# A change to a kernel

A Trainium2 kernel in raw Bass. Each change is traced through the code before it is run; then its result is given, and at the end why.

## The inputs

From the reference program:

~~~python
D_MODEL = 2048
BATCH = 1
SEQ = 128
DEPTH = 2
DEC_BATCH = 1
DEC_SEQ = 128
PAST_LEN = 128
GRID_W = 64
HEAD_DIM = 64
BLK = 128
A_HEADS = 8
A_KV_HEADS = 2
A_GROUP = A_HEADS // A_KV_HEADS
WIN = 128
DIFF_HEADS = 4
DIFF_V_DIM = 2 * HEAD_DIM
NA_HEADS = 8
NA_ROWS = 8
NA_COLS = 16
F_GROUPS = 4
F_GROUP_W = 128
N_BRANCH = 4
BR_W = A_HEADS * HEAD_DIM
IN_W = A_HEADS * HEAD_DIM + 2 * A_KV_HEADS * HEAD_DIM + 2 * DIFF_HEADS * 2 * HEAD_DIM + DIFF_HEADS * DIFF_V_DIM + 3 * NA_HEADS * HEAD_DIM + F_GROUPS * F_GROUP_W
N_GROUPS = 4
EXP_PER_GROUP = 4
N_EXPERTS = N_GROUPS * EXP_PER_GROUP
TOP_K = 2
D_EXPERT = 256
ROPE_BASE = 10000.0
EPS = 1e-6
NEG = -1e30
kernel_name = 'hybrid_diffusion_prefix_trunk_step'
F32 = jnp.float32
_drawn_inputs = setup_inputs
def setup_inputs(seed: int = 0) -> dict:
    key = jax.random.key(seed)
    ks = iter(jax.random.split(key, 40))
    def nrm(shape, scale=1.0):
        return jax.random.normal(next(ks), shape, F32) * scale
    D = D_MODEL
    return {
        'x_prompt': nrm((BATCH, SEQ, D)),
        'x_sample': nrm((DEC_BATCH, DEC_SEQ, D)),
        'cache_attn_k': nrm((DEC_BATCH, DEPTH, PAST_LEN, A_KV_HEADS, HEAD_DIM)),
        'cache_attn_v': nrm((DEC_BATCH, DEPTH, PAST_LEN, A_KV_HEADS, HEAD_DIM)),
        'cache_diff_k': nrm((DEC_BATCH, DEPTH, PAST_LEN, DIFF_HEADS, 2, HEAD_DIM)),
        'cache_diff_v': nrm((DEC_BATCH, DEPTH, PAST_LEN, DIFF_HEADS, DIFF_V_DIM)),
        'cache_na_k': nrm((DEC_BATCH, DEPTH, PAST_LEN, NA_HEADS, HEAD_DIM)),
        'cache_na_v': nrm((DEC_BATCH, DEPTH, PAST_LEN, NA_HEADS, HEAD_DIM)),
        'c': nrm((DEC_BATCH, D)),
        'c_ctx': nrm((D,)),
        'w_mod': nrm((DEPTH, D, 6 * D), D ** -0.5),
        'b_mod': nrm((DEPTH, 6 * D), 0.01),
        'norm1_g': 1.0 + nrm((DEPTH, D), 0.05),
        'w_in': nrm((DEPTH, D, IN_W), D ** -0.5),
        'attn_sink': nrm((DEPTH, A_HEADS)),
        'diff_lambda': nrm((DEPTH, 4, HEAD_DIM), 0.1),
        'diff_sub_g': 1.0 + nrm((DEPTH, DIFF_V_DIM), 0.05),
        'na_rpb': nrm((DEPTH, NA_HEADS, 2 * NA_ROWS - 1, 2 * NA_COLS - 1), 0.1),
        'w_branch': nrm((DEPTH, N_BRANCH, BR_W, D), BR_W ** -0.5),
        'w_gate': nrm((DEPTH, D, N_BRANCH * D), D ** -0.5),
        'b_gate': nrm((DEPTH, N_BRANCH * D), 0.01),
        'w_out': nrm((DEPTH, D, D), D ** -0.5),
        'norm2_g': 1.0 + nrm((DEPTH, D), 0.05),
        'w_router_group': nrm((DEPTH, D, N_GROUPS), D ** -0.5),
        'b_router_group': nrm((DEPTH, N_GROUPS), 0.01),
        'w_router_expert': nrm((DEPTH, D, N_EXPERTS), D ** -0.5),
        'b_router_expert': nrm((DEPTH, N_EXPERTS), 0.01),
        'w_exp_gate': nrm((DEPTH, N_EXPERTS, D, D_EXPERT), D ** -0.5),
        'w_exp_up': nrm((DEPTH, N_EXPERTS, D, D_EXPERT), D ** -0.5),
        'w_exp_down': nrm((DEPTH, N_EXPERTS, D_EXPERT, D), D_EXPERT ** -0.5),
        'final_g': 1.0 + nrm((D,), 0.05),
    }
def setup_inputs(seed=0):
    import zlib
    import numpy as np
    out = dict(_drawn_inputs(seed))
    spreads = {}
    factors = {'b_gate': 3.48,
     'b_router_group': 3.093,
     'attn_sink': 8.0,
     'na_rpb': 2.879,
     'b_router_expert': 3.01}
    for name, (base, spread) in spreads.items():
        noise = np.random.default_rng([zlib.crc32(name.encode()), seed]).standard_normal(out[name].shape)
        drawn = base * np.exp(spread * noise) if base else spread * noise
        out[name] = __import__('jax').numpy.asarray(drawn.astype(out[name].dtype))
    for name, factor in factors.items():
        out[name] = (out[name] * factor).astype(out[name].dtype)
    return out
~~~

## The kernel

This version passes the check below. Parts that the changes do not touch are left out, as marked.

~~~python
import math
from contextlib import ExitStack
import numpy as np
import concourse.bass as bass
from concourse import mybir
F32 = mybir.dt.float32
F32R = mybir.dt.float32r
U32 = mybir.dt.uint32
I32 = mybir.dt.int32
ALU = mybir.AluOpType
ACT = mybir.ActivationFunctionType
AX = mybir.AxisListType
P = 128
TILES = 2
PROMPT, SAMPLE = 0, 1
COLS = 512
KB = 4
RAW_SLOTS = 4
SPLIT_SLOTS = 2
MOD_SLOTS = 4
HALF = 2
HALVES = KB // HALF
HD = 64
EPS = 1e-6
GRID_W = 64
NA_ROWS, NA_COLS = 8, 16
PAD_W = 128
def need(engine, semaphore, count):
    if not (isinstance(count, int) and count <= 0):
        engine.wait_ge(semaphore, count)
class Cursor:
    def __init__(self):
        self.at = {}
        self.loop = None
        self.first = False
    def next(self, name):
        k = self.at.get(name, 0)
        self.at[name] = k + 1
        if self.loop is None:
            return k
        register, first, start, rates = self.loop
        return (register - first) * rates.get(name, 0) + k
    def done(self, name):
        k = self.next(name)
        self.at[name] -= 1
        return k
    def parity(self, name, slots):
        return self.at.get(name, 0) % slots
    def rounds(self, engine, count, body, left_out=None):
        start = dict(self.at)
        self.first = True
        body(0)
        self.first = False
# ... lines 54 to 68 left out
def shape_constants():
# ... lines 70 to 76 left out
    fourier = np.concatenate([np.cos(w), np.sin(w)], 1).astype(np.float32)
    ident = np.eye(P, dtype=np.float32)
    back = t // GRID_W * GRID_W + GRID_W - 1 - t % GRID_W
# ... lines 80 to 90 left out
    which = np.tile(np.arange(16, dtype=np.float32), (P, 1))
# ... lines 92 to 97 left out
    places, at = {}, 0
# ... lines 99 to 102 left out
def trunk(nc, io, places, sizes):
    D = io["x_prompt"].shape[2]
    DEPTH = io["attn_sink"].shape[0]
    NK = D // P
    NE, DE, IN_W = sizes
    NCH = D // COLS
    MODS = 6 * D // COLS
# ... lines 110 to 122 stand in the diff
    AQ, AK, AV, BQ, BK, BV, CQ, CK, CV, FF = 0, 512, 640, 768, 1280, 1792, 2304, 2816, 3328, 3840
    IN_CHUNKS = IN_W // COLS
    IN_REST = IN_W - IN_CHUNKS * COLS
    GROUP_N = 4
    PER = NE // GROUP_N
# ... lines 128 to 133 left out
    with ExitStack() as ctx:
        spot = [(nc.sbuf_base + 31) // 32 * 32]
        def place(name, shape, dtype=F32, at=None):
            size = 4 * int(np.prod(shape[1:]))
            where = spot[0] if at is None else at
            t = nc.alloc_sbuf_tensor_at(name, shape, dtype, offset=where)
            if at is None:
                spot[0] += (size + 31) // 32 * 32
            return t
# ... lines 143 to 152 left out
        win_low = place("win_low", [P, NK, P], F32R, at=spot[0] - 8192)
        region = spot[0]
        br_high = place("br_high", [P, NK, TILES, P], F32R)
        br_low = place("br_low", [P, NK, TILES, P], F32R)
# ... lines 157 to 163 stand in the diff
        gate_row = place("gate_row", [P, TILES, D], at=mix)
        mixer_row = place("mixer_row", [P, TILES, D], at=region + 40960)
        merged_t_high = place("merged_t_high", [P, KB, TILES, P], F32R, at=region + 57344)
        merged_t_low = place("merged_t_low", [P, KB, TILES, P], F32R, at=region + 61440)
# ... lines 168 to 172 left out
        ones_at = spot[0] - 8192
        sig = place("sig", [P, TILES, COLS], at=spot[0] - 8192)
        prod = place("prod", [P, TILES, COLS], at=spot[0] - 4096)
        p_t = place("p_t", [P, 8, P])
# ... lines 177 to 188 stand in the diff
        gains = place("gains", [P, 2 * DEPTH, NK])
        scale_t = place("scale_t", [P, NK, TILES])
        cond = place("cond", [P, NK, 32])
        sub_g = place("sub_g", [P, DEPTH])
        sinks = place("sinks", [P, DEPTH, A_H])
        small = place("small", [P, 128])
        spans = place("spans", [P, 2, NE], I32, at=spot[0] - 256)
# ... lines 196 to 211 left out
        sum_sq, rstd = small[:, 0:2], small[:, 2:4]
        lam_sum, lam_exp, lam = small[:, 4:6], small[:, 6:8], small[:, 8:9]
        top = small[:, 16:24]
        neg_top = small[:, 24:32]
# ... lines 216 to 227 stand in the diff
        back_banks = (turn_banks, (banks[4], mod_bank))
        def sem(name):
            return ctx.enter_context(nc.semaphore(name))
        raw_in = [sem(f"raw_in{i}") for i in range(RAW_SLOTS)]
        high_ready, unit_used = sem("high_ready"), sem("unit_used")
# ... lines 233 to 238 stand in the diff
        pick_in, pick_ready, vectors_in = sem("pick_in"), sem("pick_ready"), sem("vectors_in")
        bg_in, bg_clear, bg_high, bg_ready = sem("bg_in"), sem("bg_clear"), sem("bg_high"), sem("bg_ready")
        squares, mean_ready, root_ready, normed_ready = sem("squares"), sem("mean_ready"), sem("root_ready"), sem("normed_ready")
        norm_turned, norm_full, norm_high, norm_low = sem("norm_turned"), sem("norm_full"), sem("norm_high"), sem("norm_low")
        roped = sem("roped")
        cache_a_in, cache_bc_in, hankel_in, lam_in_s, router_in = sem("cache_a_in"), sem("cache_bc_in"), sem("hankel_in"), sem("lam_in_s"), sem("router_in")
        lam_sum_ready, lam_exp_ready = sem("lam_sum_ready"), sem("lam_exp_ready")
        hankel_ready = sem("hankel_ready")
        f_first, f_copied, f_second = sem("f_first"), sem("f_copied"), sem("f_second")
        qk_turned, qk_ready = sem("qk_turned"), sem("qk_ready")
        scored, top_ready, exp_ready, weights_ready = sem("scored"), sem("top_ready"), sem("exp_ready"), sem("weights_ready")
        p_turned, p_ready, pv_done, out_high, out_low = sem("p_turned"), sem("p_ready"), sem("pv_done"), sem("out_high"), sem("out_low")
        sub_squares, sub_mean, sub_root, sub_ready, sub_turned = sem("sub_squares"), sem("sub_mean"), sem("sub_root"), sem("sub_ready"), sem("sub_turned")
        row_summed, row_ready = sem("row_summed"), sem("row_ready")
        merged_turned, merged_high, merged_low = sem("merged_turned"), sem("merged_high"), sem("merged_low")
        routed, route_top, route_exp, comb_ready = sem("routed"), sem("route_top"), sem("route_exp"), sem("comb_ready")
        gate_diag_ready, mixer_diag_ready = sem("gate_diag_ready"), sem("mixer_diag_ready")
        final_in, final_scaled, out_stored, cache_stored = sem("final_in"), sem("final_scaled"), sem("out_stored"), sem("cache_stored")
        x_ready = sem("x_ready")
        numbers_in, keys_ready, keys_spread, sort_ready = sem("numbers_in"), sem("keys_ready"), sem("keys_spread"), sem("sort_ready")
# ... lines 259 to 278 left out
        GROUPS = [(j, b, t, g) for j, (b, t) in enumerate(jobs()) for g in range(2)]
        NG = len(GROUPS)
# ... lines 281 to 289 left out
        def unit(name, i):
            return io[name][bass.ds(i, 1)].rearrange("a p (k n) -> p (a k) n", k=KB)
        block = ctx.enter_context(nc.Block())
        @block.sync
        def _(sp):
            at = Cursor()
            def load(src, width=COLS):
                slot = at.parity("unit", RAW_SLOTS)
                at.next("unit")
                need(sp, low_ready[slot], at.next(f"in{slot}") * HALVES)
                sp.dma_start(raw_w[:, slot, :, 0:width], src).then_inc(raw_in[slot], 16)
            def load_mod(l, c):
                for j in range(UPC):
# ... lines 303 to 308 stand in the diff
                    load_mod(l, c)
            sp.dma_start(const[:, :], io["const"]).then_inc(start_in, 16)
# ... lines 311 to 331 left out
            for l in range(DEPTH):
# ... lines 333 to 347 left out
                                         src).then_inc(hankel_in, 16)
                def w_in_pair(i):
# ... lines 350 to 357 stand in the diff
                def mixers():
                    beside = mod_stage(l, "fourier") + mod_stage(l, "attention")
                    load_mods(beside[:1])
                    sp.wait_ge(chunk_read, LAYER_CHUNKS * l + IN_CHUNKS + 1)
                    for name, a, n in (("new_attn_k", AK, 128), ("new_attn_v", AV, 128), ("new_diff_k", BK, 512),
                                       ("new_diff_v", BV, 512), ("new_na_k", CK, 512), ("new_na_v", CV, 512)):
# ... lines 364 to 370 stand in the diff
                    sp.dma_start(cache_bc[:, 1, :], io["cache_na_v"][0, l].rearrange("s h d -> s (h d)")).then_inc(cache_bc_in, 16)
                    load_mods(beside[early:])
                def gates(n):
# ... lines 374 to 379 stand in the diff
                                mixers()
                                sp.wait_ge(bg_clear, l + 1)
                            need(sp, bg_ready, r)
                            for row in (0, 32):
# ... lines 384 to 399 stand in the diff
                def routing():
                    sp.dma_start(numbers[:, :], io["numbers"]).then_inc(numbers_in, 16)
                    load_mods(mod_stage(l, "norm") + mod_stage(l, "turn back"))
                def experts(i):
                    for h in range(2):
                        for j in range(UPC):
                            slot = at.parity("unit", RAW_SLOTS)
                            at.next("unit")
                            need(sp, low_ready[slot], at.next(f"in{slot}") * HALVES)
                            sp.dma_start(raw_w[:, slot, :, :], unit("w_exp_gate_up", (i * 2 + h + l * NE) * UPC + j)).then_inc(raw_in[slot], 16)
# ... lines 410 to 424 left out
        def _(act):
            at = Cursor()
            def split_high(width=COLS):
                slot, part = at.parity("unit", RAW_SLOTS), at.parity("unit", SPLIT_SLOTS)
# ... lines 429 to 431 left out
                for h in range(HALVES):
                    need(act, unit_used, (u - SPLIT_SLOTS) * HALVES + h + 1)
                    ks = slice(h * HALF, (h + 1) * HALF)
                    act.activation(high_w[:, part, ks, 0:width], raw_w[:, slot, ks, 0:width], ACT.Copy).then_inc(high_ready, 1)
            def split_early(half):
                if half == 0:
                    act.wait_ge(raw_in[at.parity("unit", RAW_SLOTS)], at.done(f"in{at.parity('unit', RAW_SLOTS)}") * 16 + 16)
                slot, part, u = at.parity("unit", RAW_SLOTS), at.parity("unit", SPLIT_SLOTS), at.done("unit")
                act.wait_ge(unit_used, (u - SPLIT_SLOTS) * HALVES + half + 1)
                ks = slice(half * HALF, (half + 1) * HALF)
# ... lines 442 to 454 left out
            def norm():
# ... lines 456 to 466 left out
            for l in range(DEPTH):
# ... lines 468 to 675 left out
                def window_piece(j, first):
                    at.next("window")
                    if first is not None:
                        act.wait_ge(unit_used, (at.done("unit") - UPC + 1) * HALVES)
                        ks = slice(j * KB, (j + 1) * KB)
# ... lines 681 to 716 left out
                def sorted_out(pair, after):
                    n = at.next("sorted_out")
                    act.wait_ge(unit_used, (at.done("unit") - after) * HALVES)
# ... lines 720 to 736 left out
            act.wait_ge(added, NCH * DEPTH)
            root_mean_square()
# ... lines 739 to 745 stand in the diff
                    dve.wait_ge(high_ready, u * HALVES + h + 1)
# ... lines 747 to 752 stand in the diff
                ks = slice(half * HALF, (half + 1) * HALF)
                dve.tensor_tensor(low_w[:, part, ks, :], raw_w[:, slot, ks, :], high_w[:, part, ks, :].bitcast(F32),
                                  ALU.subtract).then_inc(low_ready[slot], 1)
                if half == HALVES - 1:
                    at.next("unit")
            def mod_copy():
                m = at.next("mod_copy")
                dve.wait_ge(mod_used, m * UPC + UPC)
                need(dve, mod_turned, m)
                dve.tensor_copy(mod_sums[:, :], mod_bank[:, :]).then_inc(mod_copied, 1)
            def mod_store(layer, c):
                m = at.next("mod_store")
                dve.wait_ge(mod_turned, m + 1)
# ... lines 766 to 776 stand in the diff
                dve.tensor_scalar(sum_sq, sum_sq, 1.0 / D, EPS, ALU.mult, ALU.add)
                dve.drain()
                dve.reciprocal(rstd, sum_sq).then_inc(mean_ready, 1)
                dve.wait_ge(root_ready, n + 1)
            def norm(l, which, mod_units=0):
# ... lines 782 to 793 left out
                def scaled(t):
                    dve.tensor_scalar(normed[:, t, :], x[:, t, :], rstd[:, t:t + 1], None, ALU.mult).then_inc(normed_ready, 1)
# ... lines 796 to 821 left out
            dve.tensor_tensor(cond[:, :, 0:2].rearrange("p k w -> p w k"),
                              mod_bank[:, 0:2 * NK].rearrange("p (w k) -> p w k", w=2),
                              sig[:, 0, 0:2 * NK].rearrange("p (w k) -> p w k", w=2), ALU.mult).then_inc(cond_ready, 1)
# ... lines 825 to 829 left out
            at.at["mod_unit"] = UPC * FIRST
            dve.wait_ge(vectors_in, 16 * 4 * DEPTH)
            for l in range(DEPTH):
                dve.tensor_scalar(sub_g[:, l:l + 1], sub_g[:, l:l + 1], 1.0 - LAM[l], None, ALU.mult)
# ... lines 834 to 841 stand in the diff
                for j in range(UPC):
                    split_low(IN_REST)
# ... lines 844 to 846 left out
                for a, n in ((AQ, 10), (BQ, 16)):
                    pair = proj[:, SAMPLE, a:a + n * HD].rearrange("p (h x y f) -> p h x y f", x=2, y=2, f=HD // 4)
                    one, two = pair[:, :, :, 0, :], pair[:, :, :, 1, :]
# ... lines 850 to 859 left out
                    dve.tensor_tensor(two, two, u, ALU.add).then_inc(roped, 1)
# ... lines 861 to 865 left out
                dve.tensor_reduce(lam_sum, quad[:, :, 0, :], AX.X, ALU.add).then_inc(lam_sum_ready, 1)
                dve.wait_ge(hankel_in, 64 * (l + 1))
                dve.tensor_tensor(hankel[:, :, :], hankel[:, :, :], mask.unsqueeze(1).broadcast_to([P, C_H, P]), ALU.add).then_inc(hankel_ready, 1)
                def out_rest(first, step, t, source, scale=None):
                    n = at.next("out")
                    dve.wait_ge(out_high, n + 1)
                    s = slice(first, first + step * (source.shape[1] - 1) + 1, step)
                    if scale is None:
                        done = dve.tensor_tensor(br_low[:, s, t, :], source, br_high[:, s, t, :].bitcast(F32), ALU.subtract)
                    else:
# ... lines 876 to 886 stand in the diff
                dve.drain()
                dve.tensor_scalar(lam, lam, LAM[l], None, ALU.add)
                def tops(G):
                    j, b, t, g = GROUPS[G]
                    w, k = P * keys(t), 4 * (G % 2)
                    dve.wait_ge(scored, NG * l + G + 1)
                    for h in range(2):
                        bank, _ = score_row(G, h, t)
# ... lines 895 to 902 left out
                    dve.tensor_scalar(neg_top[:, k:k + 4], top[:, k:k + 4], -1.0, None, ALU.mult).then_inc(top_ready, 1)
                def weights(G):
# ... lines 905 to 923 left out
                    else:
                        done = dve.tensor_tensor(e, e, rsum[:, k:k + 4].unsqueeze(2).broadcast_to([P, 4, w]), ALU.mult)
                    done.then_inc(weights_ready, 1)
                tops(0)
                for G, (j, b, t, g) in enumerate(GROUPS):
# ... lines 929 to 935 stand in the diff
                    elif g == 1:
# ... lines 937 to 942 left out
                        dve.tensor_tensor(e_buf[:, G % 2, 0:512].rearrange("p (h n) -> p h n", n=P),
                                          banks[4][:, :].rearrange("p (h n) -> p h n", n=P),
                                          sub_rstd.unsqueeze(2).broadcast_to([P, B_H, P]), ALU.mult).then_inc(sub_ready, 1)
                        out_rest(4, 1, t, banks[4][:, :].rearrange("p (k n) -> p k n", n=P), scale=sub_g[:, l:l + 1])
                    mod_step(0)
                def merge(pair, b, n, after):
# ... lines 949 to 953 left out
                    dve.wait_ge(unit_used, (at.done("unit") - after) * HALVES)
# ... lines 955 to 965 left out
                def add_to_x(m, after):
# ... lines 967 to 969 left out
                    dve.wait_ge(unit_used, (at.done("unit") - after) * HALVES)
# ... lines 971 to 974 left out
                    dve.tensor_tensor(x[:, :, cols], x[:, :, cols], prod[:, :, :], ALU.add).then_inc(chunk_read, 1)
                def merged_rest():
                    for t in range(TILES):
# ... lines 978 to 989 stand in the diff
                                dve.wait_ge(bg_high, r + 1)
                                dve.tensor_tensor(bg_split[32:36, :], bg_raw[32:36, :], bg_split[32:36, :].bitcast(F32), ALU.subtract).then_inc(bg_ready, 1)
                            if j == 1 and later and (b != 2 or at.first):
# ... lines 993 to 999 stand in the diff
                            merge(proj_pair(1), 1, n, 2)
                            dve.wait_ge(row_ready, 2 * ROWS * l + ROWS)
                            split_low()
# ... lines 1003 to 1011 left out
                split_low()
                add_to_x(0, 2)
                split_low()
# ... lines 1015 to 1020 stand in the diff
                norm(l, 1, len(mod_stage(l, "norm")) * UPC // (2 * KB))
# ... lines 1022 to 1036 left out
                dve.tensor_scalar(route[:, :, 41:42], picked[:, :, 0:1], -1.0, None, ALU.mult).then_inc(route_top, 1)
# ... lines 1038 to 1040 left out
                    dve.tensor_scalar(groups_of[:, t, 0:4], constant("which")[:, 0:4], route[:, t, 40:41], None, ALU.is_equal)
                    done = dve.tensor_scalar(groups_of[:, t, 4:9], constant("which")[:, 0:5], route[:, t, 40:41], None, ALU.is_gt)
# ... lines 1043 to 1058 left out
                count, one_window, first = ranks[:, 96:100], ranks[:, 100:104], ranks[:, 104:108]
# ... lines 1060 to 1094 left out
                    dve.tensor_scalar(comb[:, t, :], constant("which"), route[:, t, 44:45], route[:, t, 46:47], ALU.is_equal, ALU.mult)
                    dve.tensor_scalar(route[:, t, 48:64], constant("which"), route[:, t, 45:46], route[:, t, 47:48], ALU.is_equal, ALU.mult)
# ... lines 1097 to 1130 left out
                def window_piece(j, first):
                    n = at.next("window")
                    if first is not None:
                        dve.wait_ge(window_high, n + 1)
                        ks = slice(j * KB, (j + 1) * KB)
# ... lines 1136 to 1205 left out
        def _(pe):
            at = Cursor()
            def chunk(highs, lows, first_block, blocks, width=COLS, bias=None):
                pair = at.parity("chunk", 2)
                need(pe, chunk_read, at.next("chunk") - 1)
                for j in range(blocks // KB):
                    part, slot = at.parity("unit", SPLIT_SLOTS), at.parity("unit", RAW_SLOTS)
# ... lines 1213 to 1229 left out
            def mod_units(units):
                for _ in range(units):
                    slot, j = at.parity("mod_unit", MOD_SLOTS), at.parity("mod_unit", UPC)
                    at.next("mod_unit")
                    if j == 0:
                        need(pe, mod_stored, at.next("mod_chunk"))
                    pe.wait_ge(mod_in[slot], at.next(f"mod_in{slot}") * 16 + 16)
                    for k in range(KB):
                        done = pe.matmul(mod_bank[32 * k:32 * k + 32, :], cond[:, j * KB + k, :], mod_w[:, slot, k, :],
                                         start=j == 0, stop=j == UPC - 1)
                    done.then_inc(mod_used, 1)
            def mod_turn():
                pe.wait_ge(mod_copied, at.next("mod_turn") + 1)
                for k in range(4):
# ... lines 1244 to 1252 stand in the diff
                t, g = i // KB, i % KB
                for k in range(g * KB, (g + 1) * KB):
                    done = pe.matmul(banks[4][:, t * 32:t * 32 + 20], by_token_t[:, k, t, :], router_raw[:, k, :], start=k == 0, stop=k == NK - 1)
                return done
            def norm(mods=0, routes=False):
                for i in range(2 * KB):
                    t, g = i // KB, i % KB
                    n = at.next("norm_group")
                    if g == 0:
                        pe.wait_ge(normed_ready, at.next("norm") + 1)
# ... lines 1263 to 1278 left out
            turn(mod_bank, 224, normed[0:4 * NK, 0, 3 * P:4 * P], 4 * NK).then_inc(start_turned, 1)
# ... lines 1280 to 1285 left out
            for l in range(DEPTH):
                norm()
                pe.wait_ge(norm_low, 2 * KB * (l + 1))
                def w_in_pair(i):
                    for h in range(2):
# ... lines 1291 to 1296 stand in the diff
                    need(pe, f_copied, n)
                    for g in range(4):
# ... lines 1299 to 1301 left out
                    mod_step(UPC)
                    pe.wait_ge(f_copied, n + 1)
                    need(pe, out_low, at.next("out"))
# ... lines 1305 to 1312 stand in the diff
                    if b == "A":
                        srcs = [row[:, AQ + i * P:AQ + (i + 1) * P] for i in range(5)]
# ... lines 1315 to 1335 left out
                def scores(G):
# ... lines 1337 to 1340 left out
                    for r, (q, k, half, head) in enumerate(heads(b, g)):
                        rows = slice(half * HD, (half + 1) * HD)
                        bank, c = score_row(G, r, t)
# ... lines 1344 to 1365 left out
                def values(G):
# ... lines 1367 to 1374 left out
                    for r in ((0, 2) if b == "B" else range(4)):
                        head = rows[r][3]
                        a, width = value_cols(b, head)
                        vals = [v[:, a:a + width] for v in ((old, new) if t == SAMPLE else (new,))]
                        for i, v in enumerate(vals):
# ... lines 1380 to 1382 left out
                            else:
                                half, slot = head % 2, (head // 4 if b == "A" else r // 2)
                                done = pe.matmul(banks[4][half * HD:(half + 1) * HD, slot * P:(slot + 1) * P], v, p_t[:, n, :], **ends)
                            n += 1
                    done.then_inc(pv_done, 1)
                    if b == "B" and g == 1:
                        pe.wait_ge(sub_ready, at.next("sub") + 1)
                        for h in range(B_H):
# ... lines 1391 to 1404 stand in the diff
                        turn_qk(j + 1)
                pe.wait_ge(out_low, at.done("out"))
# ... lines 1407 to 1411 left out
                def mixer_row_product(i):
                    pe.wait_ge(mixer_diag_ready, ROWS * l + i + 1)
                    need(pe, row_ready, 2 * ROWS * l + i - 1)
                    pe.matmul(turn_banks[i % 2][:, :], ones[:, :], diag[:, i % 2, :], start=True, stop=True).then_inc(row_summed, 1)
# ... lines 1416 to 1422 left out
                def w_out():
                    pe.wait_ge(merged_low, at.done("merged"))
# ... lines 1425 to 1438 left out
                at.rounds(pe, NCH, gates, {n: k for n, k in W_OUT_SLOTS.items() if n[:2] != "in"} | {"chunk": NCH, "merged": TILES})
# ... lines 1440 to 1445 stand in the diff
                mod_step(0)
# ... lines 1447 to 1503 left out
                def of_windows(count, body):
                    start = dict(at.at)
                    def own(*windows):
# ... lines 1507 to 1520 left out
                def expert_chunk(turned_bank, piece, row, windows):
                    pair = at.parity("chunk", 2)
                    need(pe, chunk_read, at.next("chunk") - 1)
                    for j in range(UPC):
# ... lines 1525 to 1532 left out
                        part, slot = at.parity("unit", SPLIT_SLOTS), at.parity("unit", RAW_SLOTS)
# ... lines 1534 to 1550 left out
                def experts(g):
                    for h in range(PER):
                        count = pe.value_load(spans[0:1, 1, bass.ds(g * PER + h, 1)], min_val=0, max_val=2 * P)
# ... lines 1554 to 1567 left out
                def down_units(pair, g, windows):
                    for unit in (2 * g, 2 * g + 1):
                        part, slot = at.parity("unit", SPLIT_SLOTS), at.parity("unit", RAW_SLOTS)
# ... lines 1571 to 1593 left out
                def back(out, g, sorted_chunks):
# ... lines 1595 to 1607 left out
                back(back_banks[1], GROUP_N - 1, at.done("chunk"))
        @block.gpsimd
# ... lines 1610 to 1616 stand in the diff
                    need(pool, row_summed, 2 * ROWS * l + i - 1 if i > 1 else 0)
                    for k in range(KB):
# ... lines 1619 to 1622 left out
                pool.wait_ge(mod_stored, MOD_ORDER.index((l, MODS - 1)) + 1)
# ... lines 1624 to 1630 left out
def kernel(**inputs):
# ... lines 1632 to 1640 left out
    def units(name, w):
# ... lines 1642 to 1669 left out
~~~

## The check

Each version is built for the chip and then run in the instruction-level simulator with its race detector on. The run must end, and the outputs must be finite and agree with the reference within bounds. A version can fail by a data race, a semaphore race, a deadlock, NaN or inf, wrong values, a read of memory that it has not written, or a refusal by the build. The simulator fills memory that was never written with NaN and refuses most reads of bytes that still belong to an earlier tile.

## Change 1, to the kernel above

~~~diff
--- before.py
+++ after.py
@@ -110,13 +110,14 @@
     UPC = NK // KB
     FIRST = 2 * D // COLS
     def mod_stage(l, stage):
-        spans = {"fourier": [(l, FIRST, FIRST + 2)], "attention": [(l, FIRST + 2, MODS - 2)]}
+        spans = {"fourier": [(l, 2 * FIRST, 2 * FIRST + 2)], "attention": [(l, 2 * FIRST + 2, MODS)]}
         if l + 1 < DEPTH:
-            spans = {"fourier": [(l, FIRST, FIRST + 4)], "attention": [(l, FIRST + 4, MODS)],
-                     "norm": [(l + 1, 0, FIRST - 4)], "turn back": [(l + 1, FIRST - 4, FIRST)]}
-        else:
-            spans |= {"norm": [(l, MODS - 2, MODS)]}
+            spans = {"fourier": [(l, 2 * FIRST, 2 * FIRST + 3)], "attention": [(l, 2 * FIRST + 3, MODS), (l + 1, 0, 4)],
+                     "norm": [(l + 1, 4, FIRST)]}
         return [(m, c) for m, a, b in spans.get(stage, []) for c in range(a, b)]
+    DENSE = FIRST // 2
+    IN_MODS, GATE_MODS = FIRST, FIRST + DENSE
+    DENSE_IN, DENSE_LAYER = DENSE * UPC, 3 * DENSE * UPC
     STAGES = ("fourier", "attention", "norm", "turn back")
     MOD_ORDER = [(0, c) for c in range(FIRST)] + [m for l in range(DEPTH) for s in STAGES for m in mod_stage(l, s)]
     A_H, B_H, C_H = 8, 4, 8
@@ -157,7 +158,10 @@
         proj = place("proj", [P, TILES, IN_W])
         mix = spot[0]
         final_gain = place("final_gain", [P, D], at=mix)
-        merged = place("merged", [P, TILES, COLS], at=mix)
+        in_mod_w = place("in_mod_w", [P, 2, KB, COLS], at=region)
+        in_mod_acc = place("in_mod_acc", [P, DENSE, 2, COLS], at=region + 16384)
+        gate_mod_w = place("gate_mod_w", [P, 2, HALF, COLS], at=region + 32768)
+        gate_mod_acc = place("gate_mod_acc", [P, DENSE, 2, COLS], at=mix)
         spot[0] += 4 * TILES * D
         hid_high = place("hid_high", [P, NE * 2, TILES, P], F32R, at=region)
         hid_low = place("hid_low", [P, NE * 2, TILES, P], F32R, at=region + 4 * NE * 2 * TILES * P)
@@ -177,12 +181,13 @@
         full_at = spot[0] - 4096
         full = place("full", [P, 2, COLS], at=full_at)
         cache_bc = place("cache_bc", [P, 2, 512])
+        merged = place("merged", [P, TILES, COLS], at=spot[0] - 4096)
         unsort = place("unsort", [P, GROUP_N, TILES, P], F32R, at=spot[0] - 4096)
-        bg_split = place("bg_split", [36, COLS], F32R, at=spot[0] - 4096)
         bg_raw = place("bg_raw", [36, COLS])
         lam_in = place("lam_in", [P, 4, HD], at=spot[0] - 2048)
         cache_a = place("cache_a", [P, 2, 128], at=spot[0] - 1024)
         mod_sums = place("mod_sums", [P, COLS])
+        bg_split = place("bg_split", [36, COLS], F32R, at=spot[0] - 2048)
         const = place("const", [P, places["order"][0] + 2])
         pick = place("pick", [36, 4, P], F32R)
         mod = place("mod", [P, 2, MODS * 4, 2])
@@ -216,12 +221,14 @@
         esum = small[:, 32:40]
         rsum = small[:, 40:48]
         esink = small[:, 48:56]
+        unit_cond = small[:, 96:104].rearrange("p (k w) -> p k w", w=2)
         sub_sq, sub_rstd = small[:, 56:60], small[:, 60:64]
         def constant(name):
             a, n = places[name]
             return const[:, a:a + n]
         ident, mirror, mask = constant("ident"), constant("mirror"), constant("mask")
         fourier = constant("fourier")
+        one = constant("which")[:, 1:2]
         fold = const[:, places["fold"][0]:places["fold"][0] + 2]
         banks = [ctx.enter_context(nc.psum_tensor(f"bank{i}", [P, 512], F32)) for i in range(8)]
         turn_banks, mod_bank = banks[5:7], banks[7]
@@ -233,6 +240,8 @@
         low_ready = [sem(f"low_ready{i}") for i in range(RAW_SLOTS)]
         chunk_read, gate_ready = sem("chunk_read"), sem("gate_ready")
         mod_in = [sem(f"mod_in{i}") for i in range(MOD_SLOTS)]
+        dense_in = [sem(f"dense_in{i}") for i in range(2)]
+        dense_used, dense_summed, dense_stored = sem("dense_used"), sem("dense_summed"), sem("dense_stored")
         mod_used, mod_copied, mod_turned, mod_stored = sem("mod_used"), sem("mod_copied"), sem("mod_turned"), sem("mod_stored")
         hid_turned, hid_high_ready, hid_stored = sem("hid_turned"), sem("hid_high_ready"), sem("hid_stored")
         start_in, start_turned, cond_sig, cond_ready = sem("start_in"), sem("start_turned"), sem("cond_sig"), sem("cond_ready")
@@ -303,6 +312,10 @@
                     slot = at.parity("mod_unit", MOD_SLOTS)
                     need(sp, mod_used, at.next("mod_unit") - MOD_SLOTS + 1)
                     sp.dma_start(mod_w[:, slot, :, :], unit("w_mod", (c + l * MODS) * UPC + j)).then_inc(mod_in[slot], 16)
+            def load_dense(tile, c, j, ks):
+                slot = at.parity("dense", 2)
+                need(sp, dense_used, at.next("dense") - 1)
+                sp.dma_start(tile[:, slot, :, :], unit("w_mod", c * UPC + j)[:, ks, :]).then_inc(dense_in[slot], 16)
             def load_mods(chunks):
                 need(sp, unit_used, (at.done("unit") - UPC) * HALVES if chunks else 0)
                 for l, c in chunks:
@@ -350,8 +363,14 @@
                     for h in range(2):
                         for j in range(UPC):
                             load(unit("w_in", (i * 2 + h + l * IN_CHUNKS) * UPC + j))
+                            if j % 2 and not (h == 0 and at.first):
+                                mod_unit(2 * h + j // 2, i)
                         if h == 0 and at.first:
                             operands()
+                            mod_unit(0, i)
+                            mod_unit(1, i)
+                def mod_unit(d, i):
+                    load_dense(in_mod_w, l * MODS + IN_MODS + d, i, slice(0, KB))
                 at.rounds(sp, IN_CHUNKS // 2, w_in_pair)
                 for j in range(UPC):
                     load(unit("w_in_rest", l * UPC + j), IN_REST)
@@ -364,7 +383,7 @@
                         dst = io[name][0, l]
                         dst = dst.rearrange("s h m d -> s (h m d)") if name == "new_diff_k" else dst.rearrange("s h d -> s (h d)")
                         sp.dma_start(dst, proj[:, PROMPT, a:a + n]).then_inc(cache_stored, 16)
-                    early = len(mod_stage(l, "fourier")) + 7
+                    early = len(mod_stage(l, "fourier")) + 1 + len(mod_stage(l, "attention")) // 2
                     load_mods(beside[1:early])
                     sp.wait_ge(pv_done, NG * l + 6)
                     sp.dma_start(cache_bc[:, 0, :], io["cache_na_k"][0, l].rearrange("s h d -> s (h d)")).then_inc(cache_bc_in, 16)
@@ -374,6 +393,8 @@
                     for b in range(4):
                         for j in range(UPC):
                             load(unit("w_gate", (n + (l * 4 + b) * NCH) * UPC + j))
+                            if j % 2 == 0 and (b or not at.first):
+                                mod_half(b, n, j // 2)
                         if b == 0:
                             r = at.next("bg")
                             if at.first:
@@ -384,16 +405,23 @@
                                 sp.dma_start(bg_raw[row:row + 4, :],
                                              io["b_gate"][l].rearrange("(b n) -> b n", b=4)[:, bass.ds(n * COLS, COLS)]
                                              ).then_inc(bg_in, 16)
+                            if at.first:
+                                sp.wait_ge(pv_done, NG * (l + 1))
+                                sp.wait_ge(cache_stored, 16 * 6 * (l + 1))
+                                for h in range(2):
+                                    mod_half(b, n, h)
                         load(unit("w_branch", n + (l * 4 + b) * NCH))
                         if b == 1 and not at.first:
                             w_out(n - 1)
+                def mod_half(d, n, h):
+                    load_dense(gate_mod_w, l * MODS + GATE_MODS + d, n, slice(h * HALF, (h + 1) * HALF))
                 def w_out(quarter):
                     for m in range(NCH):
                         load(unit("w_out", (m + l * NCH) * UPC + quarter))
                 at.rounds(sp, NCH, gates, W_OUT_SLOTS)
                 w_out(NCH - 1)
                 def merge():
-                    sp.wait_ge(cache_stored, 16 * 6 * (l + 1))
+                    sp.wait_ge(dense_used, DENSE_LAYER * (l + 1))
                     sp.dma_start(router_raw[:, :, 0:4], io["w_router_group"][l].rearrange("(k p) n -> p k n", p=P)).then_inc(router_in, 16)
                     sp.dma_start(router_raw[:, :, 4:20], io["w_router_expert"][l].rearrange("(k p) n -> p k n", p=P)).then_inc(router_in, 16)
                 merge()
@@ -739,7 +767,7 @@
         @block.vector
         def _(dve):
             at = Cursor()
-            def split_low(width=COLS):
+            def split_low(width=COLS, beside=None):
                 slot, part = at.parity("unit", RAW_SLOTS), at.parity("unit", SPLIT_SLOTS)
                 u = at.next("unit")
                 for h in range(HALVES):
@@ -747,6 +775,25 @@
                     ks = slice(h * HALF, (h + 1) * HALF)
                     dve.tensor_tensor(low_w[:, part, ks, 0:width], raw_w[:, slot, ks, 0:width],
                                       high_w[:, part, ks, 0:width].bitcast(F32), ALU.subtract).then_inc(low_ready[slot], 1)
+                    if beside is not None:
+                        beside(h)
+            def unit_rows(i):
+                dve.drain()
+                dve.tensor_copy(unit_cond, cond[:, bass.ds(i * KB, KB), 0:2])
+            def dense_wait():
+                slot = at.parity("dense", 2)
+                at.next("dense")
+                dve.wait_ge(dense_in[slot], at.next(f"dense_in{slot}") * 16 + 16)
+                return slot
+            def dense_product(acc, weights, k, w):
+                row = unit_cond[:, k, w:w + 1]
+                if at.first and k == 0:
+                    return dve.tensor_scalar(acc, weights, row, None, ALU.mult)
+                return dve.scalar_tensor_tensor(acc, weights, row, acc, ALU.mult, ALU.add)
+            def dense_store(layer, c, bank):
+                dve.wait_ge(dense_summed, at.next("dense_store") + 1)
+                own = mod[:, layer, 4 * c:4 * (c + DENSE), :]
+                dve.tensor_tensor(own, own, bank[:, 0:8 * DENSE].rearrange("p (k w) -> p k w", w=2), ALU.add).then_inc(dense_stored, 1)
             def split_early(half):
                 slot, part, u = at.parity("unit", RAW_SLOTS), at.parity("unit", SPLIT_SLOTS), at.done("unit")
                 dve.wait_ge(high_ready, u * HALVES + half + 1)
@@ -766,11 +813,13 @@
                 own = mod[:, layer, bass.ds(c * 4, 4), :]
                 dve.tensor_tensor(own, own, mod_bank[:, 0:8].rearrange("p (k w) -> p k w", w=2), ALU.add).then_inc(mod_stored, 1)
             def mod_step(units):
-                if at.done("mod_store") < at.done("mod_copy"):
-                    mod_store(*MOD_ORDER[at.done("mod_store")])
-                at.at["mod_unit"] = at.done("mod_unit") + units
-                if at.done("mod_unit") // UPC > at.done("mod_copy"):
-                    mod_copy()
+                for unit in range(max(units, 1)):
+                    if at.done("mod_store") < at.done("mod_copy"):
+                        mod_store(*MOD_ORDER[at.done("mod_store")])
+                    if units:
+                        at.at["mod_unit"] = at.done("mod_unit") + 1
+                    if at.done("mod_unit") // UPC > at.done("mod_copy"):
+                        mod_copy()
             def root_mean_square():
                 n = at.next("norm")
                 dve.wait_ge(squares, 2 * n + 2)
@@ -834,8 +883,19 @@
             for l in range(DEPTH):
                 norm(l, 0)
                 def w_in_pair(i):
-                    for j in range(2 * UPC):
-                        split_low()
+                    unit_rows(i)
+                    for d in range(DENSE):
+                        slot = at.parity("dense", 2)
+                        def products(k):
+                            dve.drain()
+                            if k == 0:
+                                dense_wait()
+                            for w in range(2):
+                                done = dense_product(in_mod_acc[:, d, w, :], in_mod_w[:, slot, k, :], k, w)
+                            if k == KB - 1:
+                                done.then_inc(dense_used, 1)
+                        split_low(beside=products)
+                        split_low(beside=lambda h: products(HALVES + h))
                     at.next("chunk")
                     at.next("chunk")
                 at.rounds(dve, IN_CHUNKS // 2, w_in_pair)
@@ -876,11 +936,11 @@
                         done = dve.scalar_tensor_tensor(br_low[:, s, t, :], source, scale, br_high[:, s, t, :].bitcast(F32),
                                                         ALU.mult, ALU.subtract)
                     done.then_inc(out_low, 1)
+                dense_store(l, IN_MODS, turn_banks[0])
                 for t in (SAMPLE, PROMPT):
                     mod_step(UPC)
                     out_rest(4 * BRANCH["F"], 1, t, banks[4][:, :].rearrange("p (g n) -> p g n", n=P))
-                    if len(mod_stage(l, "fourier")) > TILES:
-                        mod_step(UPC)
+                    mod_step(UPC * len(mod_stage(l, "fourier")) // TILES - UPC)
                 mod_step(0)
                 dve.wait_ge(lam_exp_ready, l + 1)
                 dve.tensor_tensor(lam, lam_exp[:, 0:1], lam_exp[:, 1:2], ALU.subtract)
@@ -929,7 +989,7 @@
                     weights(G)
                     if G + 1 < NG:
                         tops(G + 1)
-                    mod_step(UPC)
+                    mod_step(UPC * len(mod_stage(l, "attention")) // NG)
                     if b != "B":
                         first, step = (g, 2) if b == "A" else (8 + 2 * g, 1)
                         out_rest(first, step, t, banks[4][:, 0:2 * P].rearrange("p (k n) -> p k n", n=P))
@@ -978,12 +1038,27 @@
                         dve.wait_ge(merged_high, at.next("merged") + 1)
                         dve.tensor_tensor(merged_t_low[:, :, t, :], turn_banks[t][:, :].rearrange("p (k n) -> p k n", n=P),
                                           merged_t_high[:, :, t, :].bitcast(F32), ALU.subtract).then_inc(merged_low, 1)
+                def half_products(d, j):
+                    if j == 0:
+                        return None
+                    slot = (j - 1) // 2
+                    def product(h):
+                        k, w = (j - 1) % 2, h
+                        if w == 0:
+                            dve.drain()
+                        if k == 0 and w == 0:
+                            assert dense_wait() == slot
+                        done = dense_product(gate_mod_acc[:, d, w, :], gate_mod_w[:, slot, k, :], slot * HALF + k, w)
+                        if k and w:
+                            done.then_inc(dense_used, 1)
+                    return product
                 def gates(n):
                     r = at.next("bg")
+                    unit_rows(n)
                     for b in range(4):
                         later = b or not at.first
                         for j in range(UPC):
-                            split_low()
+                            split_low(beside=half_products(b, j))
                             if b == 2 and j < 2 and not at.first:
                                 add_to_x(NCH - 2 + j, 2)
                             if b == 0 and j == 1:
@@ -993,7 +1068,7 @@
                                 merge(proj_pair((b + 3) % 4), (b + 3) % 4, n if b else n - 1, 2)
                             if b == 1 and j == UPC - 1 and not at.first:
                                 merged_rest()
-                        split_low()
+                        split_low(beside=half_products(b, UPC))
                         if b == 1 and not at.first:
                             split_low()
                             split_low()
@@ -1015,6 +1090,7 @@
                 add_to_x(1, 2)
                 add_to_x(2, 1)
                 add_to_x(3, 0)
+                dense_store(l, GATE_MODS, mod_bank)
                 at.at["row"] = 2 * ROWS * l + 2 * ROWS
                 dve.wait_ge(router_in, 32 * (l + 1))
                 dve.memset(route[:, :, 0:8], -3e38)
@@ -1244,9 +1320,19 @@
                     done = pe.matmul(mod_bank[:, 2 * k:2 * k + 2], mod_sums[:, k * P:(k + 1) * P], fold, start=True, stop=True)
                 done.then_inc(mod_turned, 1)
             def mod_step(units):
-                if at.done("mod_unit") // UPC > at.done("mod_turn"):
-                    mod_turn()
-                mod_units(units)
+                for unit in range(max(units, 1)):
+                    if at.done("mod_unit") // UPC > at.done("mod_turn"):
+                        mod_turn()
+                    if units:
+                        mod_units(1)
+            def dense_sums(bank, acc, count):
+                pe.wait_ge(dense_used, count)
+                for d in range(DENSE):
+                    for k in range(4):
+                        for w in range(2):
+                            i = (d * 4 + k) * 2 + w
+                            done = pe.matmul(bank[:, i:i + 1], acc[:, d, w, k * P:(k + 1) * P], one, start=True, stop=True)
+                done.then_inc(dense_summed, 1)
             def turn(bank, col, src, width=P):
                 return pe.transpose(bank[:, col:col + width], src, ident[0:src.shape[0], 0:src.shape[0]])
             def route_logits(i):
@@ -1291,6 +1377,7 @@
                         chunk(in_high, in_low, 0, NK)
                 at.rounds(pe, IN_CHUNKS // 2, w_in_pair)
                 chunk(in_high, in_low, 0, NK, IN_REST)
+                dense_sums(turn_banks[0], in_mod_acc, DENSE_LAYER * l + DENSE_IN)
                 pe.wait_ge(chunk_read, LAYER_CHUNKS * l + IN_CHUNKS + 1)
                 for t in (SAMPLE, PROMPT):
                     n = at.next("fourier")
@@ -1305,8 +1392,7 @@
                     half = e_buf[:, t, :].rearrange("p (g c n) -> p g c n", g=4, c=2)
                     pe.matmul(banks[4][:, :], fourier[:, 0:P], half[:, :, 0, :], start=True, stop=False)
                     pe.matmul(banks[4][:, :], fourier[:, P:2 * P], half[:, :, 1, :], start=False, stop=True).then_inc(f_second, 1)
-                    if len(mod_stage(l, "fourier")) > TILES:
-                        mod_step(UPC)
+                    mod_step(UPC * len(mod_stage(l, "fourier")) // TILES - UPC)
                 def turn_qk(j):
                     b, t = jobs()[j]
                     row = proj[:, t, :]
@@ -1391,14 +1477,16 @@
                             done = turn(banks[4], h * P, e_buf[:, G % 2, h * P:(h + 1) * P])
                         done.then_inc(sub_turned, 1)
                 mod_step(0)
+                pe.wait_ge(dense_stored, 2 * l + 1)
                 turn_qk(0)
                 scores(0)
                 for G, (j, b, t, g) in enumerate(GROUPS):
                     if G + 1 < NG:
                         scores(G + 1)
-                    mod_step(2)
+                    units = UPC * len(mod_stage(l, "attention")) // NG
+                    mod_step(units // 2)
                     turn_weights(G)
-                    mod_units(UPC - 2)
+                    mod_step(units - units // 2)
                     values(G)
                     mod_step(0)
                     if g == 0 and j + 1 < len(jobs()):
@@ -1440,6 +1528,8 @@
                 pe.wait_ge(chunk_read, at.done("chunk"))
                 turn_merged()
                 w_out()
+                dense_sums(mod_bank, gate_mod_acc, DENSE_LAYER * (l + 1))
+                pe.wait_ge(dense_stored, 2 * l + 2)
                 at.at["row"] = 2 * ROWS * l + ROWS
                 pe.wait_ge(router_in, 32 * (l + 1))
                 norm(len(mod_stage(l, "norm")) * UPC // (2 * KB), routes=True)
@@ -1610,7 +1700,7 @@
         def _(pool):
             for l in range(DEPTH):
                 pool.wait_ge(pv_done, NG * (l + 1))
-                pool.wait_ge(mod_stored, MOD_ORDER.index((l, FIRST + 3)) + 1)
+                pool.wait_ge(dense_stored, 2 * l + 1)
                 pool.memset(ones[:, :], 1.0)
                 for i in range(ROWS):
                     t, g = i // KB, i % KB
~~~

### Trace

1. Hunks in order.
- `mod_stage`, `DENSE`, `IN_MODS`, `GATE_MODS`, `DENSE_LAYER`: chunk schedule.
- `in_mod_w`, `in_mod_acc`, `gate_mod_w`, `gate_mod_acc` placed over `br_high`, `br_low`, `proj` and mix.
- `merged` moves over `cache_bc`; `bg_split` moves over `mod_sums`.
- `unit_cond`, `one`, and semaphores `dense_in[2]`, `dense_used`, `dense_summed`, `dense_stored`.
- SP: `load_dense`, `mod_unit`, `mod_half`, a new `early`, a moved `cache_stored` wait.
- DVE: `beside` callbacks, `dense_product`, `dense_store`, a per-unit `mod_step`.
- PE: `dense_sums` into `turn_banks[0]` and `mod_bank`, two `dense_stored` waits, a per-unit `mod_step`.
- Pool: waits for `dense_stored` instead of a `mod_stored` index.

2. Coverage of chunks. D=2048 gives MODS=24, FIRST=8, DENSE=4, UPC=4. Layer 0: 0..7 at the start, 8..11 and 12..15 dense, 16..18 fourier, 19..23 plus layer 1's 0..3 attention, layer 1's 4..7 norm. Layer 1: 16,17 fourier, 18..23 attention, norm empty. Every chunk occurs once. Three branches, two tiles and two groups give NG=12; 4*9//12=3 and 4*6//12=2 are exact. Fourier: 6 units per tile in layer 0, 4 in layer 1, also exact.

3. Dense counts. `w_in_pair` runs 4 rounds with 4 loads: 16 = `DENSE_IN`. `gates` runs 4 rounds with 8 halves: 32. The total is 48 = `DENSE_LAYER`. Both per-round counts are even, so slots 0 and 1 alternate equally in the unrolled and looped bodies. Load n waits for `dense_used` >= n-1, meaning loads 0..n-2 are consumed, which frees slot n%2. Each slot has its own semaphore, so the intermediate-count hazard the Trainium skill's DMA page describes for a shared semaphore does not arise.

4. Can the in phase deadlock? In the first round DVE splits half 0 of unit 0 and waits for dense load 0. SP issues four units, `operands()`, then loads 0 and 1. The inside of `operands()` is left out. Afterwards load 2 follows unit 5, whose slot needs unit 1 split, and DVE needs load 2 at unit 4. Load 3 follows unit 7 and needs load 1 consumed at unit 3. In a later round load 0 follows unit 1 and needs the previous load 2 consumed at unit 5; load 1 needs the previous load 3, finished at unit 7. DVE reaches each without a later SP issue.

5. Gates phase. In the first round DVE waits at j=1 for half 0, which SP issues after `mixers()`, the bg loads, `pv_done` and `cache_stored`. None of these needs a gate unit. Later, half 1 of branch b needs the previous half 1 consumed at that branch's j=4; that unit was loaded earlier. `half_products` maps j=1,2 to slot 0 and j=3,4 to slot 1, so the assert holds.

6. Arithmetic. `unit_cond` holds blocks i*4..i*4+3, as the PE's `cond[:, j * KB + k, :]` does. The first product overwrites only where `at.first and k == 0`, and the rest accumulate. Is the DVE read-after-write safe? In phase one each k begins with `dve.drain()`. In phase two w=1 has none of its own, but the previous w=1 write is a unit back and the drain at w=0 lies between. `unit_rows` drains before its copy, and a drain precedes the first use.

7. Sum over partitions: stationary fp32 [128,128], moving `one` [128,1], whose value is `which`[1]=1. Column i=(d*4+k)*2+w matches the `(k w)` view of 32 columns and the 16 rows of `mod`. Repeated `start=True` clears bits, not data, per the Trainium skill's PSUM page; no column is accumulated again. `dense_store` has one PSUM input, which is legal.

8. Banks. `turn_banks[0]` is read by DVE; `pe.wait_ge(dense_stored, 2 * l + 1)` stands before `turn_qk(0)`. Which banks the first Fourier product uses is left out; the wait on `chunk_read` beside it points to the chunk banks. For `mod_bank`, the PE waits for `dense_stored` 2l+2 at once, and its prior DVE readers precede the final `dense_used`.

9. Mod steps in layer 0. After the start, 32 units. Fourier reaches 44, with copies 9, 10 and 11 at 36, 40 and 44. G=0 ends at 47. In G=1 the PE issues unit 48, then its second step waits for `mod_copied` 12; DVE copies at 48 inside `mod_step(3)`, and its next iteration stores after `mod_turned`. G=3 ends at 56; both sides finish with `mod_step(0)`. G=11 ends at 80, turned and stored. Pairing agrees.

10. SP `early`. Layer 0: 8 chunks, 32 units, the last needing `mod_used` 28 = 12+16, reached in G=5. Layer 1: 6 chunks, 24 units, needing 20 = 8+12, again G=5. Each comes before `pv_done` 6, so the cache load is not delayed into a cycle.

11. Bytes. `in_mod_w` is 16384 at region; `in_mod_acc` is 16384 above it. Both are dead before ACT writes `br_high`, since `dense_sums` waits for `dense_used` and Fourier products follow on the PE. `gate_mod_w` spans 32768..40960, ending where `mixer_row` begins; `pv_done` and `cache_stored` guard the projections. `router_raw` now waits for all 48 dense uses. `gate_mod_acc` fills mix exactly; the gate row products follow the second `dense_stored`.

12. In layer 1 `in_mod_w` lies over `hid_high`, last read by the PE's down products. `low_ready` on four loads does not order those reads. Only `operands()` stands between, and placing the first dense loads after it suggests its waits cover them; the lines are left out.

13. `bg_split` over `mod_sums`: DVE's last `mod_step(0)` waits for the last turn. ACT's copy needs `bg_in`, behind `bg_clear`, whose increment is left out. If DVE does it after attention, the order is closed. In the other direction, the norm stage's `mod_copy` waits for `mod_used` of PE matmuls that follow the bg reads.

14. `unit_cond` columns 96..103: `spans` covers 64..95 of `small`, so they miss each other. `merged` over `cache_bc` is written after all `pv_done`; `unsort` comes later. Pool needs gate chunks 8..11, exactly what `dense_stored` 2l+1 publishes.

15. Weighing: no printed line yields a fault. The riskiest new access is layer 1's first `in_mod_w` load over `hid_high`; its ordering rests on the unseen `operands()`, and printed lines close only the later reuse, through `pe.wait_ge(dense_used, count)`. Next is `bg_split` over `mod_sums`. If either were open the result would be a data race. The forecast is a pass.

Verdict before the run: it passes the check (chance of passing: 73 in 100).

### Result

The version passed the check. It also gave the right result on a Trainium2 chip.

## Why change 1 passed

A near version read memory that it had not written, or went out of bounds:

~~~text
RuntimeError: Attempt to read data for sbuf tensor bg_split_86 (id: 43) accessed memory that's potentially conflicting with
  - merged_84 (line 140, 
~~~

From that version to this one:

~~~diff
--- before.py
+++ after.py
@@ -184,9 +184,9 @@
         merged = place("merged", [P, TILES, COLS], at=spot[0] - 4096)
         unsort = place("unsort", [P, GROUP_N, TILES, P], F32R, at=spot[0] - 4096)
-        bg_split = place("bg_split", [36, COLS], F32R, at=spot[0] - 4096)
         bg_raw = place("bg_raw", [36, COLS])
         lam_in = place("lam_in", [P, 4, HD], at=spot[0] - 2048)
         cache_a = place("cache_a", [P, 2, 128], at=spot[0] - 1024)
         mod_sums = place("mod_sums", [P, COLS])
+        bg_split = place("bg_split", [36, COLS], F32R, at=spot[0] - 2048)
         const = place("const", [P, places["order"][0] + 2])
         pick = place("pick", [36, 4, P], F32R)
@@ -787,6 +787,4 @@
                 return slot
             def dense_product(acc, weights, k, w):
-                if w == 0:
-                    dve.drain()
                 row = unit_cond[:, k, w:w + 1]
                 if at.first and k == 0:
@@ -890,4 +888,5 @@
                         slot = at.parity("dense", 2)
                         def products(k):
+                            dve.drain()
                             if k == 0:
                                 dense_wait()
@@ -1046,4 +1045,6 @@
                     def product(h):
                         k, w = (j - 1) % 2, h
+                        if w == 0:
+                            dve.drain()
                         if k == 0 and w == 0:
                             assert dense_wait() == slot
~~~

The place where it could most easily have broken is the bias tile during the gates. `merged` now lies over the 4096 bytes of `cache_bc`, and each round of `gates` writes it branch by branch. The same round needs the rows that ACT and DVE put in `bg_split`, likely as the bias of each branch's gate chunk.

In the near version `bg_split` stood at `spot[0] - 4096`, the start of those bytes, so its 2048 bytes were the first half of `merged`. A merge replaced them while later branches still needed the bias. The message reports a read of `bg_split_86` in bytes that potentially conflict with `merged_84`. It does not name the reader, and the order of merge and read is inferred from the rounds of `gates`. Before the change `merged` stood at `mix`, so the old place was safe.

Here `bg_split` stands at `spot[0] - 2048` after `mod_sums`, exactly the 2048 bytes of that tile. No printed line of `gates` copies into `mod_sums`. DVE's last `mod_step(0)` of attention waits in `mod_store` for `mod_turned`, so the PE has read the sums. The next `mod_copy` waits for `mod_used` of matmuls queued behind the gates, and the Trainium skill (TensorE) states that matmuls complete in program order.

The deciding rule comes from the code and the message: two tiles live in the same span need separate bytes.

The trace in hindsight. Step 13 came nearest: it ordered `bg_split` against `mod_sums` in both directions. Step 14 separately closed "`merged` over `cache_bc`". Neither set `bg_split` beside `merged`, the pair on which the near version failed, so the trace never stated why the second move was needed. Recounted, the 48 dense uses, the ends at 44 and 80 units, the G=5 thresholds and the byte spans agree. Step 12 rested on the left-out `operands()`, step 13 on the unseen `bg_clear` increment, and step 8 guessed the Fourier banks. The pass settles those doubts for the simulator's check, and the chip gave the right result, without showing which lines order them.

To carry over. When a tile with a long life moves onto bytes that other tiles alias by offset, list every tile placed at those bytes and compare their live spans pairwise, here `merged` against `bg_split` within one round of `gates`.
